# A change to a kernel

A Trainium2 kernel in Tile. Each change is traced through the code before it is run; then its result is given, and at the end why.

## The inputs

From the reference program:

~~~python
D_MODEL = 1024
BATCH = 1
SEQ = 512
DEPTH = 2
A_PATTERNS = ((128, 1), (512, 4), (2048, 16))
A_GROUPS = 3
A_HEADS = 8
A_HEAD_DIM = 64
A_WIDTH = A_HEADS * A_HEAD_DIM
A_BLOCK = 128
M_HEADS = 16
M_Q_LORA = 256
M_KV_LORA = 128
M_NOPE = 64
M_ROPE = 32
M_V = 64
M_WIDTH = M_HEADS * M_V
ROPE_THETA = 10000.0
Q_BLOCK = 128
REL_BUCKETS = 32
REL_MAX_DIST = 2048
N_BIAS_HEADS = A_GROUPS * A_HEADS
EPS = 1e-6
NEG_INF = -1e30
SPLIT_SIZES = (3 * A_GROUPS * A_WIDTH, A_WIDTH, M_Q_LORA, M_KV_LORA, M_ROPE, M_WIDTH, 2 * D_MODEL)
D_IN = sum(SPLIT_SIZES)
SPLIT_IDX = tuple(sum(SPLIT_SIZES[:i + 1]) for i in range(len(SPLIT_SIZES) - 1))
kernel_name = 'hybrid_dilated_mla_gated_block'
_drawn_inputs = setup_inputs
def setup_inputs(seed: int = 0) -> dict:
    key = jax.random.key(seed)
    ks = jax.random.split(key, 16)
    n = jax.random.normal
    f32 = jnp.float32
    x = n(ks[0], (BATCH, SEQ, D_MODEL), f32)
    c = n(ks[1], (BATCH, D_MODEL), f32)
    positions = jnp.broadcast_to(jnp.arange(SEQ, dtype=jnp.int32)[None], (BATCH, SEQ))
    w_ada = n(ks[2], (DEPTH, D_MODEL, 3 * D_MODEL), f32) * (0.5 * D_MODEL ** -0.5)
    b_ada = n(ks[3], (DEPTH, 3 * D_MODEL), f32) * 0.01
    norm_g = 1.0 + 0.01 * n(ks[4], (DEPTH, D_MODEL), f32)
    w_in = n(ks[5], (DEPTH, D_MODEL, D_IN), f32) * D_MODEL ** -0.5
    q_norm_g = 1.0 + 0.01 * n(ks[6], (DEPTH, M_Q_LORA), f32)
    w_uq = n(ks[7], (DEPTH, M_Q_LORA, M_HEADS * (M_NOPE + M_ROPE)), f32) * M_Q_LORA ** -0.5
    kv_norm_g = 1.0 + 0.01 * n(ks[8], (DEPTH, M_KV_LORA), f32)
    w_ukv = n(ks[9], (DEPTH, M_KV_LORA, M_HEADS * (M_NOPE + M_V)), f32) * M_KV_LORA ** -0.5
    w_out_a = n(ks[10], (DEPTH, A_WIDTH, D_MODEL), f32) * A_WIDTH ** -0.5
    w_out_b = n(ks[11], (DEPTH, M_WIDTH, D_MODEL), f32) * M_WIDTH ** -0.5
    w_o = n(ks[12], (DEPTH, D_MODEL, D_MODEL), f32) * D_MODEL ** -0.5
    rel_bias = n(ks[13], (REL_BUCKETS, N_BIAS_HEADS), f32) * 0.5
    final_norm_g = 1.0 + 0.01 * n(ks[14], (D_MODEL,), f32)
    return {'x': x, 'c': c, 'positions': positions, 'w_ada': w_ada, 'b_ada': b_ada, 'norm_g': norm_g,
            'w_in': w_in, 'q_norm_g': q_norm_g, 'w_uq': w_uq, 'kv_norm_g': kv_norm_g, 'w_ukv': w_ukv,
            'w_out_a': w_out_a, 'w_out_b': w_out_b, 'w_o': w_o, 'rel_bias': rel_bias, 'final_norm_g': final_norm_g}
def setup_inputs(seed=0):
    import zlib
    import numpy as np
    out = dict(_drawn_inputs(seed))
    spreads = {}
    factors = {'b_ada': 8.0,
     'norm_g': 8.0,
     'q_norm_g': 8.0,
     'w_uq': 2.794,
     'kv_norm_g': 8.0,
     'rel_bias': 4.104,
     'final_norm_g': 5.751}
    for name, (base, spread) in spreads.items():
        noise = np.random.default_rng([zlib.crc32(name.encode()), seed]).standard_normal(out[name].shape)
        drawn = base * np.exp(spread * noise) if base else spread * noise
        out[name] = __import__('jax').numpy.asarray(drawn.astype(out[name].dtype))
    for name, factor in factors.items():
        out[name] = (out[name] * factor).astype(out[name].dtype)
    return out
~~~

## The kernel

This version passes the check below. Parts that the changes do not touch are left out, as marked.

~~~python
import math
from contextlib import ExitStack
import numpy as np
import concourse.bass as bass
import concourse.tile as tile
from concourse import mybir
from concourse._compat import with_exitstack
F32 = mybir.dt.float32
F32R = mybir.dt.float32r
I32 = mybir.dt.int32
AF = mybir.ActivationFunctionType
ALU = mybir.AluOpType
D = 1024
S = 512
DEPTH = 2
NT = 4
KC = 8
REL_BUCKETS = 32
REL_MAX_DIST = 2048
EPS = 1e-6
NEG = -1e30
MAGIC = 12582912.0
SA = 0.125
COL_Q, COL_K, COL_V = 0, 1536, 3072
COL_AZ = 4608
COL_CQ = 5120
COL_CKV = 5376
COL_KR = 5504
COL_MZ = 5536
COL_GATE = 6560
UW = 384
BW = UW + 512
INV_FREQ = [float.fromhex(t) for t in (
# ... lines 34 to 37 left out
C_EYE, C_MASK, C_SEL, C_FREQ, C_SGN, C_W = 0, 128, 640, 768, 769, 770
def _t5_bucket(dist):
    exact = REL_BUCKETS // 2
    d = np.maximum(dist, 1).astype(np.float32)
    large = exact + (np.log(d / np.float32(exact)) / np.float32(math.log(REL_MAX_DIST / exact))
                     * np.float32(REL_BUCKETS - exact)).astype(np.int32)
    return np.where(dist < exact, dist, np.minimum(large, REL_BUCKETS - 1))
def _split12(v, n):
    out = []
    for _ in range(n - 1):
        m, e = math.frexp(v)
        p = math.ldexp(math.floor(m * 4096.0), e - 12)
        out.append(p)
        v -= p
    out.append(float(np.float32(v)))
    return out
def _consts():
# ... lines 55 to 59 left out
    m = np.arange(128)
    c[:64, C_SEL:C_SEL + 128] = (r[:, None] % 32 == m[None, :] % 32)
    c[:64, C_FREQ] = np.array(INV_FREQ, np.float32)[r % 16]
    c[:64, C_SGN] = np.where((r >= 32) & (r < 48), -1.0, 1.0)
    oh = np.zeros((REL_BUCKETS, BW), np.float32)
    bm = np.zeros((24, BW), np.float32)
    for e in range(UW):
        j = 255 - e
        if 0 <= j <= 128:
            oh[_t5_bucket(np.array(j)), e] = 1.0
        else:
            bm[:, e] = NEG
    for g in (1, 2):
        for e in range(256):
            delta = 127 - e
            x = UW + 256 * (g - 1) + e
            if delta >= 0 and (g == 1 or delta % 4 == 0):
                oh[_t5_bucket(np.array(4 * delta)), x] = 1.0
            else:
                bm[:, x] = NEG
    return c, oh, bm
def f32(ap):
    return ap.bitcast(F32)
@with_exitstack
def trunk(ctx, tc, x, c, positions, w_ada, b_ada, norm_g, w_in, q_norm_g, w_uq, kv_norm_g, w_ukv,
          w_out_a, w_out_b, w_o, rel_bias, final_norm_g, cst, ohb, bmask, out):
    nc = tc.nc
    V, A, G, T = nc.vector, nc.scalar, nc.gpsimd, nc.tensor
    dma = nc.sync.dma_start
    cp = ctx.enter_context(tc.tile_pool(name="cp", bufs=1))
    sb = ctx.enter_context(tc.tile_pool(name="sb", bufs=1))
    dp = ctx.enter_context(tc.tile_pool(name="dp", bufs=1, space=bass.MemoryType.DRAM))
    ps = ctx.enter_context(tc.tile_pool(name="ps", bufs=1, space=bass.MemoryType.PSUM))
    BUFS = dict(hTh=8, hTl=8, stage=3, wh=3, wl=3, qh=4, ql=4, kh=4, kl=4, v=12, lat=6, p=8, ph=3, pl=3,
                pth=3, ptl=3, zs=2, yy=2, gt=1, bias=3, acc=2, ahl=1)
    cnt = [0]
    def nm(s):
        cnt[0] += 1
        return f"{s}_{cnt[0]}"
    def t2(tag, dt=F32, shape=(128, 512)):
        return sb.tile(list(shape), dt, tag=tag, name=nm(tag), bufs=BUFS[tag])
    def small(shape, tag, bufs=2, dt=F32):
        return sb.tile(list(shape), dt, tag=tag, name=nm(tag), bufs=bufs)
    def bank(tag, dt=F32):
        return ps.tile([128, 512], dt, tag=tag, name=nm(tag), bufs=dict(pj=2, s=3, t=2, o=1)[tag])
    def mm(o, l, r, start, stop):
        T.matmul(o, l, r, start=start, stop=stop, skip_group_check=True)
    cs = cp.tile([128, C_W], F32, name="cs")
    dma(cs, cst)
    eye = cs[:, C_EYE:C_EYE + 128]
    mask = cs[:, C_MASK:C_MASK + 512]
    eye_r = cp.tile([128, 128], F32R, name="eye_r")
    V.tensor_copy(eye_r, eye)
    sel_r = cp.tile([64, 128], F32R, name="sel_r")
    V.tensor_copy(sel_r, cs[:64, C_SEL:C_SEL + 128])
    one_f = t2("acc", F32, (128, 128))
    V.memset(one_f, 1.0)
    one_r = cp.tile([128, 128], F32R, name="one_r")
    V.tensor_copy(one_r, one_f)
    one2 = one_r[:, 0:2]
    def col8(src, n):
        t = cp.tile([128, n], F32, name=nm("col"))
        dma(t, src.rearrange("(k p) -> p k", p=128))
        return t
    c_raw = col8(c[0], KC)
    cact = cp.tile([128, KC], F32, name="cact")
    A.activation(cact, c_raw, AF.Tanh, scale=0.5)
    V.tensor_scalar(cact, cact, 1.0, 0.5, ALU.add, ALU.mult)
    V.tensor_tensor(cact, cact, c_raw, ALU.mult)
    chl = cp.tile([128, KC, 2], F32R, name="chl")
    A.activation(chl[:, :, 0], cact, AF.Copy)
    V.tensor_tensor(chl[:, :, 1], cact, f32(chl[:, :, 0]), ALU.subtract)
    def split(dst_h, dst_l, src, lo=None):
        A.activation(dst_h, src, AF.Copy)
        (lo or G).tensor_tensor(dst_l, src, f32(dst_h), ALU.subtract)
    def load_w(src, nk, cols):
        st = sb.tile([128, 1024], F32, tag="stage", name=nm("stage"), bufs=BUFS["stage"])
        st = st[:, :nk * cols].rearrange("p (k c) -> p k c", k=nk)
        dma(st, src.rearrange("(k p) c -> p k c", p=128))
        return st
    def wpair(nk, cols):
        return tuple(sb.tile([128, 1024], F32R, tag=t, name=nm(t), bufs=BUFS[t])[:, :nk * cols]
                     .rearrange("p (k c) -> p k c", k=nk) for t in ("wh", "wl"))
    def wload(src, nk, cols):
        st = load_w(src, nk, cols)
        w = wpair(nk, cols)
        split(*w, st)
        return w
    def proj(o, w, rhs, nk, first=True):
        wh, wl = w
        for k in range(nk):
            xh, xl = rhs[k]
            mm(o, wh[:, k, :], xh, first and k == 0, False)
            mm(o, wl[:, k, :], xh, False, False)
            mm(o, wh[:, k, :], xl, False, k == nk - 1)
    def ada_cols(l, c0, dst, bcol, on_pe=False):
        st = load_w(w_ada[l][:, c0:c0 + 128], KC, 128)
        pj = bank("pj")
        if on_pe:
            wh, wl = wpair(KC, 128)
            split(wh, wl, st)
            for k in range(KC):
                mm(pj[:, 0:2], wh[:, k, :], chl[:, k, :], k == 0, False)
                mm(pj[:, 0:2], wl[:, k, :], chl[:, k, :], False, k == KC - 1)
            t = small([128, 2], "adt")
            V.tensor_copy(t, pj[:, 0:2])
            V.scalar_tensor_tensor(dst, t[:, 0:1], t[:, 1:2], bcol, ALU.add, ALU.add)
            return
        acc = t2("acc", F32, (128, 128))
        V.tensor_scalar(acc, st[:, 0, :], cact[:, 0:1], None, ALU.mult)
        for k in range(1, KC):
            V.scalar_tensor_tensor(acc, st[:, k, :], cact[:, k:k + 1], acc, ALU.mult, ALU.add)
        hl = t2("ahl", F32R, (128, 256))
        split(hl[:, :128], hl[:, 128:], acc)
        mm(pj[:, 0:2], hl[:, :128], one2, True, False)
        mm(pj[:, 0:2], hl[:, 128:], one2, False, True)
        V.tensor_tensor(dst, pj[:, 0:1], bcol, ALU.add)
    def rsqrt(v, n):
# ... lines 178 to 184 left out
        for _ in range(4):
# ... lines 186 to 188 left out
        return y
    def mean_sq_bc(tiles_groups, denoms):
        st = bank("pj")
        first = True
        ng = len(tiles_groups)
        for g, tiles in enumerate(tiles_groups):
            for i, xt in enumerate(tiles):
                sq = t2("p")
                V.tensor_tensor(sq, xt, xt, ALU.mult)
                sh, sl = t2("ph", F32R), t2("pl", F32R)
                split(sh, sl, sq)
                for t in range(NT):
                    o = st[:, 2 * (g * NT + t):2 * (g * NT + t) + 2]
                    mm(o, sh[:, 128 * t:128 * t + 128], one2, first, False)
                    mm(o, sl[:, 128 * t:128 * t + 128], one2, False, i == len(tiles) - 1)
                    first = False
        n = NT * ng
        v = small([128, n], "ms")
        for g in range(ng):
            V.tensor_scalar(v[:, g * NT:(g + 1) * NT],
                            st[:, 2 * g * NT:2 * (g + 1) * NT].rearrange("p (n t) -> p n t", t=2)[:, :, 0],
                            1.0 / denoms[g], EPS, ALU.mult, ALU.add)
        r = rsqrt(v, n)
        res = []
        for g in range(ng):
            bc = bank("pj")
            dh, dl = t2("ph", F32R), t2("pl", F32R)
            for t in range(NT):
                sl_ = slice(128 * t, 128 * t + 128)
                rc = r[:, g * NT + t:g * NT + t + 1]
                A.activation(dh[:, sl_], eye, AF.Copy, scale=rc)
                V.scalar_tensor_tensor(dl[:, sl_], eye, rc, f32(dh[:, sl_]), ALU.mult, ALU.subtract)
                mm(bc[:, sl_], one_r, dh[:, sl_], t == 0, False)
                mm(bc[:, sl_], one_r, dl[:, sl_], False, True)
            res.append(bc)
        return res
    def make_h(xT, Ac, Bc):
        bc, = mean_sq_bc([xT], [D])
        res = []
        for k in range(KC):
            u = t2("p")
            V.tensor_tensor(u, xT[k], bc, ALU.mult)
            hh, hl = t2("hTh", F32R), t2("hTl", F32R)
            A.activation(hh, u, AF.Identity, scale=Ac[:, k:k + 1], bias=Bc[:, k:k + 1])
            V.tensor_scalar(u, u, Ac[:, k:k + 1], Bc[:, k:k + 1], ALU.mult, ALU.add)
            G.tensor_tensor(hl, u, f32(hh), ALU.subtract)
            res.append((hh, hl))
        return res
    def ada_AB(l, first=False):
        ng = col8(norm_g[l], KC)
        bs = col8(b_ada[l][0:2 * D], 2 * KC)
        Ac = cp.tile([128, KC], F32, name=nm("Ac"))
        Bc = cp.tile([128, KC], F32, name=nm("Bc"))
        for i in range(KC):
            ada_cols(l, D + 128 * i, Ac[:, i:i + 1], bs[:, KC + i:KC + i + 1])
            V.scalar_tensor_tensor(Ac[:, i:i + 1], Ac[:, i:i + 1], 1.0, ng[:, i:i + 1], ALU.add, ALU.mult)
            ada_cols(l, 128 * i, Bc[:, i:i + 1], bs[:, i:i + 1], on_pe=first)
        return Ac, Bc
    def ada_gate(l):
        Gc = cp.tile([128, KC], F32, name=nm("Gc"))
        bs = col8(b_ada[l][2 * D:], KC)
        for i in range(KC):
            ada_cols(l, 2 * D + 128 * i, Gc[:, i:i + 1], bs[:, i:i + 1])
        V.tensor_scalar(Gc, Gc, 0.25, None, ALU.mult)
        return Gc
    XTAGS = ["qh", "ql", "kh", "kl"] * 2
    xT = [t2(t) for t in XTAGS]
    for t in range(NT):
        xs = sb.tile([128, 1024], F32, tag="stage", name=nm("stage"), bufs=BUFS["stage"])
        dma(xs, x[0, 128 * t:128 * t + 128, :])
        xh, xl = (a[:, 0, :] for a in wpair(1, D))
        split(xh, xl, xs)
        for k4 in range(2):
            pj = bank("pj")
            for i in range(4):
                k = 4 * k4 + i
                mm(pj[:, 128 * i:128 * i + 128], xh[:, 128 * k:128 * k + 128], eye_r, i == 0, False)
                mm(pj[:, 128 * i:128 * i + 128], xl[:, 128 * k:128 * k + 128], eye_r, False, True)
            for i in range(4):
                e = V.tensor_copy if i % 2 else A.copy
                e(xT[4 * k4 + i][:, 128 * t:128 * t + 128], pj[:, 128 * i:128 * i + 128])
    AB0 = ada_AB(0, True)
    bvec = dp.tile([24, BW], F32, name="bvec")
    btile = dp.tile([8, 128, 512], F32, name="btile")
    def build_bias():
        oh = sb.tile([128, 1024], F32, tag="stage", name=nm("stage"), bufs=BUFS["stage"])[:REL_BUCKETS, :BW]
        bm = sb.tile([128, 1024], F32, tag="stage", name=nm("stage"), bufs=BUFS["stage"])[:24, :BW]
        dma(oh, ohb)
        dma(bm, bmask)
        rb = cp.tile([REL_BUCKETS, 24], F32, name="rb")
        dma(rb, rel_bias)
        V.tensor_scalar(rb, rb, 1.0 / SA, None, ALU.mult)
        for c0 in range(0, BW, 512):
            n = min(512, BW - c0)
            pj = bank("pj")
            mm(pj[:24, :n], rb, oh[:, c0:c0 + n], True, True)
            V.tensor_tensor(bm[:, c0:c0 + n], bm[:, c0:c0 + n], pj[:24, :n], ALU.add)
        dma(bvec, bm)
        bv = bvec[:, :]
        for pq in range(4):
            src = bass.AP(tensor=bv.tensor, offset=bv.offset + 127 - pq, ap=[[BW, 8], [-4, 32], [1, 256]])
            dma(btile[:, 32 * pq:32 * pq + 32, 0:256], src)
        for g in (1, 2):
            src = bass.AP(tensor=bv.tensor, offset=bv.offset + 8 * g * BW + UW + 256 * (g - 1) + 127,
                          ap=[[BW, 8], [-1, 128], [1, 128]])
            dma(btile[:, :, 128 + 128 * g:256 + 128 * g], src)
    build_bias()
    TQe = cp.tile([128, 512], F32, name="TQe")
    TQo = cp.tile([128, 512], F32, name="TQo")
    def build_rope():
        pi_ = t2("yy", I32)
        dma(pi_[:64, :], positions[0:1, :].to_broadcast([64, S]))
        pos = t2("zs")[:64, :]
        V.tensor_copy(pos, pi_[:64, :])
        fr = cs[:64, C_FREQ:C_FREQ + 1]
        r = t2("yy")[:64, :]
        V.tensor_scalar(r, pos, fr, None, ALU.mult)
        e = t2("zs")[:64, :]
        k = t2("p")[:64, :]
        u = t2("p")[:64, :]
        big = _split12(2.0 * math.pi * 2048.0, 4)
        two = _split12(2.0 * math.pi, 4)
        G.memset(e, 0.0)
        for period, parts in ((2.0 * math.pi * 2048.0, big), (2.0 * math.pi, two)):
            V.tensor_scalar(k, r, 1.0 / period, None, ALU.mult)
            V.tensor_scalar(k, k, MAGIC, None, ALU.add)
            V.tensor_scalar(k, k, -MAGIC, None, ALU.add)
            for i, pt in enumerate(parts):
                V.tensor_scalar(u, k, -pt, None, ALU.mult)
                dst = r if i < 2 else e
                V.tensor_tensor(dst, dst, u, ALU.add)
        V.tensor_tensor(r, r, e, ALU.add)
        ab = t2("p")[:64, :]
        A.activation(ab[:32, :], r[:32, :], AF.Abs)
        V.tensor_scalar(ab[:32, :], ab[:32, :], -1.0, math.pi / 2, ALU.mult, ALU.add)
        lim = 3.1415925
        V.tensor_scalar(ab[32:64, :], r[32:64, :], lim, -lim, ALU.min, ALU.max)
        A.activation(TQo[:64, :], ab, AF.Sin, scale=cs[:64, C_SGN:C_SGN + 1])
        G.memset(TQo[64:128, :], 1.0)
        G.memset(TQe[0:64, :], 1.0)
        V.tensor_copy(TQe[64:128, :], TQo[0:64, :])
    xd = dp.tile([KC, 128, 512], F32, name="xd")
    yd = dp.tile([12, 128, 512], F32, name="yd")
    gd = dp.tile([16, 128, 512], F32, name="gd")
    def perm(ap, p):
        return ap.rearrange("d (t q a) -> d q t a", t=4, q=4)[:, p]
    def phase(ap, p):
        return ap.rearrange("d (i q) -> d q i", q=4)[:, p]
    def layer(l, xT, Ac, Bc, hooks):
        w = w_in[l]
        for k in range(KC):
            dma(xd[k], xT[k])
        hT = make_h(xT, Ac, Bc)
        xT.clear()
        def proj_tiles(col, cols, use):
            for i in range(cols // 128):
                wt = wload(w[:, col + 128 * i:col + 128 * i + 128], KC, 128)
                pj = bank("pj")
                proj(pj, wt, hT, KC)
                use(i, pj)
        def zgate(col):
            out_ = []
            def use(i, pj):
                z = t2("zs")
                A.activation(z, pj, AF.Tanh, scale=0.5)
                V.scalar_tensor_tensor(z, z, 1.0, pj, ALU.add, ALU.mult)
                out_.append(z)
            proj_tiles(col, 256, use)
            return out_
        def a_qk(j):
            res = []
            for g in range(3):
                pair = []
                for nm_, base in (("q", COL_Q), ("k", COL_K)):
                    col = base + 512 * g + 128 * j
                    wt = wload(w[:, col:col + 128], KC, 128)
                    pj = bank("pj")
                    proj(pj, wt, hT, KC)
                    h, lo = t2(nm_ + "h", F32R), t2(nm_ + "l", F32R)
                    src, dh, dl = pj, h, lo
                    if g > 0:
                        src = pj.rearrange("d (i q) -> d q i", q=4)
                        dh, dl = (a.rearrange("d (q i) -> d q i", q=4) for a in (h, lo))
                    elif nm_ == "q":
                        src = pj.rearrange("d (t a q) -> d t q a", t=4, q=4)
                        dh, dl = (a.rearrange("d (t q a) -> d t q a", t=4, q=4) for a in (h, lo))
                    A.activation(dh, src, AF.Copy)
                    V.tensor_tensor(dl, src, f32(dh), ALU.subtract)
                    pair.append((h, lo))
                res.append(pair)
            return res
        def v_evac(pj, n):
            v = t2("v", F32R)
            src = pj[:, :64 * n].rearrange("p (i e c) -> p i e c", e=2, c=64)
            b = v[:, :128 * n]
            hi = bass.AP(tensor=b.tensor, offset=b.offset, ap=[list(b.ap[0]), [256, n // 2], [192, 2], [1, 64]])
            lo0 = b[:, 64:128 * n]
            lo = bass.AP(tensor=b.tensor, offset=lo0.offset, ap=[list(b.ap[0]), [256, n // 2], [64, 2], [1, 64]])
            A.activation(hi, src, AF.Copy)
            V.tensor_tensor(lo, src, f32(hi), ALU.subtract)
            return v
        def a_v(half):
            res = []
            for g in range(3):
                col = COL_V + 512 * g + 256 * half
                ws = [wload(w[512 * i:512 * i + 512, col:col + 256], 4, 256) for i in range(2)]
                vt = []
                for t in range(NT):
                    pj = bank("pj")
                    o = pj[:, :256]
                    for k in range(KC):
                        xh, xl = hT[k]
                        wh, wl = ws[k // 4]
                        if g == 0:
                            ah, al = xh[:, 128 * t:128 * t + 128], xl[:, 128 * t:128 * t + 128]
                        else:
                            ah, al = phase(xh, t), phase(xl, t)
                        mm(o, ah, wh[:, k % 4, :], k == 0, False)
                        mm(o, al, wh[:, k % 4, :], False, False)
                        mm(o, ah, wl[:, k % 4, :], False, k == KC - 1)
                    vt.append(v_evac(pj, 4))
                res.append(vt)
            return res
        G0_BLOCKS = ((1, 0, 0, 256), (2, 0, 256, 256), (3, 1, 0, 256), (0, 1, 256, 128))
        def a_scores(j, e, qk, stat):
            r0 = slice(64 * e, 64 * e + 64)
            bt = t2("bias")
# ... lines 416 to 418 left out
            def scores(o, g, qsl, ksl):
                (qh, ql), (kh, kl) = qk[g]
                mm(o, qsl(qh)[r0], ksl(kh)[r0], True, False)
                mm(o, qsl(qh)[r0], ksl(kl)[r0], False, False)
                mm(o, qsl(ql)[r0], ksl(kh)[r0], False, True)
# ... lines 424 to 452 left out
            return pp
        def swap_blocks(dst, src):
            for qb in range(4):
                for p in range(4):
                    V.tensor_copy(dst[32 * p:32 * p + 32, :, qb], src[32 * qb:32 * qb + 32, :, p])
        def a_factors(stat):
# ... lines 459 to 471 left out
            M = small([128, 2, 4], "M")
# ... lines 473 to 477 left out
            L = small([128, 2, 2, 4], "L")
# ... lines 479 to 492 left out
        evac_flip = [0]
        def evac(dst, src):
            evac_flip[0] ^= 1
            if evac_flip[0]:
                A.activation(dst, f32(src), AF.Copy)
            else:
                V.tensor_copy(dst, f32(src))
        def scaled_split(p, blocks):
            h, lo = t2("ph", F32R), t2("pl", F32R)
            for c0, n, f in blocks:
                sl = slice(c0, c0 + n)
                A.activation(h[:, sl], p[:, sl], AF.Copy, scale=f)
                V.scalar_tensor_tensor(lo[:, sl], p[:, sl], f, f32(h[:, sl]), ALU.mult, ALU.subtract)
            return h, lo
        def transposed(srcs):
            res = []
            n = 128 * len(srcs)
            for i, tag in enumerate(("pth", "ptl")):
                tp = bank("t", F32R)
                for b, s in enumerate(srcs):
                    T.transpose(tp[:, 128 * b:128 * b + 128], s[i], eye_r)
                pt = t2(tag, F32R)
                evac(pt[:, :n], tp[:, :n])
                res.append(pt)
            return res
        def cols(hl, c0):
            return tuple(a[:, c0:c0 + 128] for a in hl)
        def a_pv(e, pp, f0, f12, vt, hh):
            o = bank("o")
            vs = slice(128 * hh, 128 * hh + 128)
            def pv(osl, vtile, ptiles, c0, n, first, last):
                mm(osl, vtile[:, vs], ptiles[0][:, c0:c0 + n], first, False)
                mm(osl, vtile[:, vs], ptiles[1][:, c0:c0 + n], False, last)
# ... lines 526 to 529 left out
            pa = transposed([own[0], prev[1], own[1], prev[2]])
            pv(o[:, 0:256], vt[0][0], pa, 0, 256, True, False)
            pv(o[:, 128:384], vt[0][1], pa, 256, 256, False, False)
            pb = transposed([own[2], prev[3], own[3]])
            pv(o[:, 256:512], vt[0][2], pb, 0, 256, False, False)
            pv(o[:, 384:512], vt[0][3], pb, 256, 128, False, False)
            for g in (1, 2):
                hl = scaled_split(pp[1 + g], [(128 * p, 128, f12[:, g - 1, p:p + 1]) for p in range(4)])
                pt = transposed([cols(hl, 128 * p) for p in range(4)])
                for p in range(4):
                    pv(perm(o, p), vt[g][p], pt, 128 * p, 128, False, g == 2 and p == 3)
            return o
        def o_evac(y, e, o, reorder=False):
            d, r = (slice(0, 64), slice(64, 128)) if e == 0 else (slice(64, 128), slice(0, 64))
            yo, oa, ob = y[d, :], o[d, :], o[r, :]
            if reorder:
                yo = yo.rearrange("d (t a q) -> d t q a", t=4, q=4)
                oa, ob = (a.rearrange("d (t q a) -> d t q a", t=4, q=4) for a in (oa, ob))
            A.activation(yo, ob, AF.Copy)
            V.tensor_tensor(yo, oa, yo, ALU.add)
        def a_attn(j, qk, vt, z):
            stat = (small([128, 2, 4], "m0"), small([128, 2, 4], "l0"),
                    small([128, 2, 2, 4], "m12"), small([128, 2, 2, 4], "l12"))
            y = t2("yy")
            pps = [a_scores(j, e, qk, stat) for e in range(2)]
            f0, f12 = a_factors(stat)
            for e in range(2):
                o = a_pv(e, pps[e], f0[:, e], f12[:, :, e], vt, 2 * (j % 2) + e)
                o_evac(y, e, o, True)
            G.tensor_tensor(y, y, z, ALU.mult)
            dma(yd[j], y)
        qk = a_qk(0)
        vt = a_v(0)
        z = zgate(COL_AZ)
        for j in range(4):
            a_attn(j, qk, vt, z[j % 2])
            if j < 3:
                qk = a_qk(j + 1)
            if j == 1:
                vt = a_v(1)
                z = zgate(COL_AZ + 256)
            hooks(f"a{j}")
        lat = []
        def lat_use(i, pj):
            t = t2("p")
            V.tensor_copy(t, pj)
            lat.append(t)
        proj_tiles(COL_CQ, 256, lat_use)
        proj_tiles(COL_CKV, 128, lat_use)
        gq = small([128, 2], "gq")
        dma(gq, q_norm_g[l].rearrange("(k p) -> p k", p=128))
        gkv = small([128, 1], "gkv")
        dma(gkv, kv_norm_g[l].rearrange("(k p) -> p k", p=128))
        bcs = mean_sq_bc([lat[0:2], lat[2:3]], [256, 128])
        latr = []
        for i in range(3):
            u = lat[i]
            V.scalar_tensor_tensor(u, u, gq[:, i:i + 1] if i < 2 else gkv, bcs[0 if i < 2 else 1], ALU.mult, ALU.mult)
            h, lo = t2("lat", F32R), t2("lat", F32R)
            split(h, lo, u)
            latr.append((h, lo))
        cqT, ckvT = latr[:2], latr[2:]
        st = load_w(w[:, COL_KR:COL_KR + 32], KC, 32)
        kwh, kwl = wpair(KC, 64)
        for d0, s0, n in ((0, 0, 32), (32, 16, 16), (48, 0, 16)):
            split(kwh[:, :, d0:d0 + n], kwl[:, :, d0:d0 + n], st[:, :, s0:s0 + n])
        pj = bank("pj")
        proj(pj[:64, :], (kwh, kwl), hT, KC)
        tk = t2("p")
        V.tensor_tensor(tk[:64, :], pj[:64, :], TQo[:64, :], ALU.mult)
        th, tl = t2("ph", F32R), t2("pl", F32R)
        split(th[:64, :], tl[:64, :], tk[:64, :])
        pj = bank("pj")
        mm(pj, sel_r, th[:64, :], True, False)
        mm(pj, sel_r, tl[:64, :], False, True)
        K = [(t2("kh", F32R), t2("kl", F32R)) for _ in range(4)]
        for e in range(4):
            d = slice(64, 128) if e % 2 == 0 else slice(0, 64)
            A.activation(K[e][0][d, :], pj[d, :], AF.Copy)
            V.tensor_tensor(K[e][1][d, :], pj[d, :], f32(K[e][0][d, :]), ALU.subtract)
        def m_weights(q):
            st = load_w(w_uq[l][:, 384 * q:384 * q + 384], 2, 384)
            uh, ul = (a[:, 0, :] for a in wpair(1, 1024))
            for k in range(2):
                sv = st[:, k, :].rearrange("p (i e c) -> p i e c", e=2, c=96)
                def put(off, pstep, s0, n):
                    dst = []
                    for ut in (uh, ul):
                        b = ut[:, 512 * k + off:]
                        dst.append(bass.AP(tensor=b.tensor, offset=b.offset, ap=[list(b.ap[0]), [256, 2], [pstep, 2], [1, n]]))
                    split(dst[0], dst[1], sv[:, :, :, s0:s0 + n])
                put(0, 192, 0, 64)
                put(64, 64, 64, 32)
                put(96, 64, 80, 16)
                put(112, 64, 64, 16)
            st2 = load_w(w_ukv[l][:, 512 * q:512 * q + 512], 1, 512)
            kh, kl = t2("bias", F32R), t2("bias", F32R)
            split(*(a.rearrange("p (s h c) -> p h s c", s=2, c=64) for a in (kh, kl)),
                  st2[:, 0, :].rearrange("p (h s c) -> p h s c", s=2, c=64))
            return uh, ul, kh, kl
        def m_v(kh, kl):
            vts = []
            ch, cl = ckvT[0]
            vh, vl = kh[:, 256:512], kl[:, 256:512]
            for t in range(NT):
                sl = slice(128 * t, 128 * t + 128)
                pj = bank("pj")
                o = pj[:, :256]
                mm(o, ch[:, sl], vh, True, False)
                mm(o, cl[:, sl], vh, False, False)
                mm(o, ch[:, sl], vl, False, True)
                vts.append(v_evac(pj, 4))
            return vts
        def m_k(i, kh, kl):
            ch, cl = ckvT[0]
            wh, wl = kh[:, 128 * i:128 * i + 128], kl[:, 128 * i:128 * i + 128]
            pj = bank("pj")
            mm(pj, wh, ch, True, False)
            mm(pj, wl, ch, False, False)
            mm(pj, wh, cl, False, True)
            for e in range(2):
                d = slice(0, 64) if e == 0 else slice(64, 128)
                kh_, kl_ = K[2 * i + e]
                A.activation(kh_[d, :], pj[d, :], AF.Copy)
                V.tensor_tensor(kl_[d, :], pj[d, :], f32(kh_[d, :]), ALU.subtract)
# ... lines 655 to 668 left out
        M_BLOCKS = ((3, 0, 0), (2, 1, 0), (0, 1, 384), (1, 2, 0))
        MS = float(np.float32(96.0 ** -0.5))
        def m_head(q, vts, hh):
            qh, ql = q
            kh, kl = K[hh]
            m = small([128, 4], "mm")
            ls = small([128, 4], "ml_")
            nms = small([128, 4], "mn_")
            sp = [bank("s") for _ in range(3)]
            pp = [t2("p") for _ in range(3)]
            for qb, pc, c0 in M_BLOCKS:
                n = 128 * qb + 128
                o = sp[pc][:, c0:c0 + n]
                qs = slice(128 * qb, 128 * qb + 128)
                mm(o, qh[:, qs], kh[:, :n], True, False)
                mm(o, qh[:, qs], kl[:, :n], False, False)
                mm(o, ql[:, qs], kh[:, :n], False, True)
                pt = pp[pc][:, c0:c0 + n]
                V.tensor_tensor_reduce(pt, o, mask[:, 512 - n:512], 1.0, -3e38, ALU.add, ALU.max, m[:, qb:qb + 1])
                V.tensor_scalar(nms[:, qb:qb + 1], m[:, qb:qb + 1], -MS, None, ALU.mult)
                A.activation(pt, pt, AF.Exp, bias=nms[:, qb:qb + 1], scale=MS, accum_out=ls[:, qb:qb + 1])
            V.reciprocal(ls, ls)
            pcs = [scaled_split(pp[i], [(c0, 128 * qb + 128, ls[:, qb:qb + 1]) for qb, pc, c0 in M_BLOCKS if pc == i])
                   for i in range(3)]
            at = {qb: (pcs[pc], c0) for qb, pc, c0 in M_BLOCKS}
            o = bank("o")
            vs = slice(128 * hh, 128 * hh + 128)
            for kb in range(4):
                n = 512 - 128 * kb
                pt = transposed([cols(at[qb][0], at[qb][1] + 128 * kb) for qb in range(kb, 4)])
                mm(o[:, 128 * kb:], vts[kb][:, vs], pt[0][:, :n], kb == 0, False)
                mm(o[:, 128 * kb:], vts[kb][:, vs], pt[1][:, :n], False, kb == 3)
            return o
        for q in range(4):
            uh, ul, kh, kl = m_weights(q)
            vts = m_v(kh, kl)
            z = zgate(COL_MZ + 256 * q)
            for i in range(2):
                m_k(i, kh, kl)
                y = t2("yy")
                for e in range(2):
                    qt = m_q(i, e, uh, ul)
                    o = m_head(qt, vts, 2 * i + e)
                    o_evac(y, e, o)
                G.tensor_tensor(y, y, z[i], ALU.mult)
                dma(yd[4 + 2 * q + i], y)
            hooks(f"m{q}")
        for ct in range(16):
            col = COL_GATE + 128 * (ct // 2) + D * (ct % 2)
            pj = bank("pj")
            proj(pj, wload(w[:, col:col + 128], KC, 128), hT, KC)
            g = t2("gt")
            A.activation(g, pj, AF.Tanh, scale=0.5)
            dma(gd[ct], g)
        tags = ["v"] * 12 + ["lat"] * 6 + ["qh", "ql", "kh", "kl"] + ["qh", "ql"]
        yr = []
        for i in range(12):
            y = t2("p")
            dma(y, yd[i])
            h, lo = t2(tags[2 * i], F32R), t2(tags[2 * i + 1], F32R)
            split(h, lo, y)
            yr.append((h, lo))
        yar, ymr = yr[:4], yr[4:]
        mr = []
        mtags = ["pth", "ptl"] * 3 + ["ph", "pl"] * 3 + ["p"] * 4
        for c2 in range(4):
            parts = []
            for a, wv, yv, tag in ((0, w_out_a, yar, "zs"), (1, w_out_b, ymr, "yy")):
                gs = []
                for i in range(2):
                    col = 256 * c2 + 128 * i
                    g = t2(tag)
                    dma(g, gd[2 * (2 * c2 + i) + a])
                    pj = bank("pj")
                    proj(pj, wload(wv[l][:, col:col + 128], len(yv), 128), yv, len(yv))
                    V.scalar_tensor_tensor(g, g, 1.0, pj, ALU.add, ALU.mult)
                    gs.append(g)
                parts.append(gs)
            for i in range(2):
                G.tensor_tensor(parts[0][i], parts[0][i], parts[1][i], ALU.add)
                ct = 2 * c2 + i
                h, lo = t2(mtags[2 * ct], F32R), t2(mtags[2 * ct + 1], F32R)
                split(h, lo, parts[0][i])
                mr.append((h, lo))
        xn = []
        Gc = hooks("gate")
        for ct in range(KC):
            xo = t2("bias")
            dma(xo, xd[ct])
            pj = bank("pj")
            proj(pj, wload(w_o[l][:, 128 * ct:128 * ct + 128], KC, 128), mr, KC)
            xt = t2(XTAGS[ct])
            V.scalar_tensor_tensor(xt, pj, Gc[:, ct:ct + 1], xo, ALU.mult, ALU.add)
            xn.append(xt)
        return xn
    ABs = {0: AB0}
    gates = {}
    for l in range(DEPTH):
        def hooks(where, l=l):
            if where == "a0" and l == 0:
                build_rope()
            if where == "a1":
                gates[l] = ada_gate(l)
            if where == "m1" and l + 1 < DEPTH:
                ABs[l + 1] = ada_AB(l + 1)
            if where == "gate":
                return gates[l]
        xT = layer(l, xT, ABs[l][0], ABs[l][1], hooks)
    gf = col8(final_norm_g, KC)
    bc, = mean_sq_bc([xT], [D])
    us = []
    ftags = ["v"] * 16
    for k in range(KC):
        u = t2("p")
        V.scalar_tensor_tensor(u, xT[k], gf[:, k:k + 1], bc, ALU.mult, ALU.mult)
        h, lo = t2("hTh", F32R), t2("hTl", F32R)
        split(h, lo, u)
        us.append((h, lo))
    for t in range(NT):
        for k4 in range(2):
            pj = bank("pj")
            for i in range(4):
                h, lo = us[4 * k4 + i]
                o = pj[:, 128 * i:128 * i + 128]
                mm(o, h[:, 128 * t:128 * t + 128], eye_r, i == 0, False)
                mm(o, lo[:, 128 * t:128 * t + 128], eye_r, False, True)
            ot = t2("p")
            V.tensor_copy(ot, pj)
            dma(out[0, 128 * t:128 * t + 128, 512 * k4:512 * k4 + 512], ot)
NAMES = ("x", "c", "positions", "w_ada", "b_ada", "norm_g", "w_in", "q_norm_g", "w_uq", "kv_norm_g", "w_ukv",
         "w_out_a", "w_out_b", "w_o", "rel_bias", "final_norm_g")
def kernel(**inputs):
    import concourse.bacc as bacc
    from concourse.bass_utils import run_bass_kernel_spmd
    cst, ohb, bm = _consts()
    feeds = {n: np.ascontiguousarray(inputs[n]) for n in NAMES}
    feeds.update(cst=cst, ohb=ohb, bmask=bm)
    nc = bacc.Bacc("TRN2", target_bir_lowering=False, num_devices=1)
    args = [nc.dram_tensor(f"in_{n}", a.shape, mybir.dt.from_np(a.dtype), kind="ExternalInput").ap()
            for n, a in feeds.items()]
    out = nc.dram_tensor("out_0", (1, S, D), F32, kind="ExternalOutput").ap()
    with tile.TileContext(nc, schedule_with_timeline_sim=True) as tc:
        trunk(tc, *args, out)
    r = run_bass_kernel_spmd(nc, [{f"in_{n}": a for n, a in feeds.items()}], core_ids=[0])
    return r.results[0]["out_0"]
~~~

## The check

Each version is built for the chip and then run in the instruction-level simulator with its race detector on. The run must end, and the outputs must be finite and agree with the reference within bounds. A version can fail by a data race, a semaphore race, a deadlock, NaN or inf, wrong values, a read of memory that it has not written, or a refusal by the build. The simulator fills memory that was never written with NaN and refuses most reads of bytes that still belong to an earlier tile. Tile gives a tile its slot at its first write; tiles of one tag take their slots in the order in which the code first writes them, while other ready work may be reordered; a deadlock over slots is found when the kernel is built.

## Change 1, to the kernel above

~~~diff
--- before.py
+++ after.py
@@ -90,7 +90,7 @@
     sb = ctx.enter_context(tc.tile_pool(name="sb", bufs=1))
     dp = ctx.enter_context(tc.tile_pool(name="dp", bufs=1, space=bass.MemoryType.DRAM))
     ps = ctx.enter_context(tc.tile_pool(name="ps", bufs=1, space=bass.MemoryType.PSUM))
-    BUFS = dict(hTh=8, hTl=8, stage=3, wh=3, wl=3, qh=4, ql=4, kh=4, kl=4, v=12, lat=6, p=8, ph=3, pl=3,
+    BUFS = dict(hTh=8, hTl=8, stage=3, wh=3, wl=3, qh=4, ql=4, kh=4, kl=4, v=12, lat=7, p=8, ph=3, pl=3,
                 pth=3, ptl=3, zs=2, yy=2, gt=1, bias=3, acc=2, ahl=1)
     cnt = [0]
     def nm(s):
@@ -104,24 +104,29 @@
         return ps.tile([128, 512], dt, tag=tag, name=nm(tag), bufs=dict(pj=2, s=3, t=2, o=1)[tag])
     def mm(o, l, r, start, stop):
         T.matmul(o, l, r, start=start, stop=stop, skip_group_check=True)
-    cs = cp.tile([128, C_W], F32, name="cs")
-    dma(cs, cst)
-    eye = cs[:, C_EYE:C_EYE + 128]
-    mask = cs[:, C_MASK:C_MASK + 512]
+    rows = sb.tile([128, 128], F32, tag="acc", name="rows", bufs=BUFS["acc"])
+    R_C, R_B, R_N, R_F, R_Q, R_KV, R_END = 0, 8, 56, 72, 80, 84, 86
+    dma(rows[R_C:R_B, :], c[0].rearrange("(k p) -> k p", p=128))
+    eye_t = cp.tile([128, 128], F32, name="eye")
+    dma(eye_t, cst[:, C_EYE:C_EYE + 128])
+    dma(rows[R_B:R_N, :], b_ada.rearrange("l (k p) -> (l k) p", p=128))
+    dma(rows[R_N:R_F, :], norm_g.rearrange("l (k p) -> (l k) p", p=128))
+    dma(rows[R_F:R_Q, :], final_norm_g.rearrange("(k p) -> k p", p=128))
+    dma(rows[R_Q:R_KV, :], q_norm_g.rearrange("l (k p) -> (l k) p", p=128))
+    dma(rows[R_KV:R_END, :], kv_norm_g)
+    eye = eye_t[:, :]
     eye_r = cp.tile([128, 128], F32R, name="eye_r")
     V.tensor_copy(eye_r, eye)
-    sel_r = cp.tile([64, 128], F32R, name="sel_r")
-    V.tensor_copy(sel_r, cs[:64, C_SEL:C_SEL + 128])
+    colps = bank("t")
+    T.transpose(colps[:, :R_END], rows[:R_END, :], eye[:R_END, :R_END])
+    vec = cp.tile([128, R_END], F32, name="vec")
+    V.tensor_copy(vec, colps[:, :R_END])
+    c_raw = vec[:, R_C:R_B]
     one_f = t2("acc", F32, (128, 128))
     V.memset(one_f, 1.0)
     one_r = cp.tile([128, 128], F32R, name="one_r")
     V.tensor_copy(one_r, one_f)
     one2 = one_r[:, 0:2]
-    def col8(src, n):
-        t = cp.tile([128, n], F32, name=nm("col"))
-        dma(t, src.rearrange("(k p) -> p k", p=128))
-        return t
-    c_raw = col8(c[0], KC)
     cact = cp.tile([128, KC], F32, name="cact")
     A.activation(cact, c_raw, AF.Tanh, scale=0.5)
     V.tensor_scalar(cact, cact, 1.0, 0.5, ALU.add, ALU.mult)
@@ -235,22 +240,22 @@
             res.append((hh, hl))
         return res
     def ada_AB(l, first=False):
-        ng = col8(norm_g[l], KC)
-        bs = col8(b_ada[l][0:2 * D], 2 * KC)
+        ng = vec[:, R_N + KC * l:R_N + KC * l + KC]
+        bs = vec[:, R_B + 24 * l:R_B + 24 * l + 16]
         Ac = cp.tile([128, KC], F32, name=nm("Ac"))
         Bc = cp.tile([128, KC], F32, name=nm("Bc"))
-        for i in range(KC):
+        def step(i):
             ada_cols(l, D + 128 * i, Ac[:, i:i + 1], bs[:, KC + i:KC + i + 1])
             V.scalar_tensor_tensor(Ac[:, i:i + 1], Ac[:, i:i + 1], 1.0, ng[:, i:i + 1], ALU.add, ALU.mult)
             ada_cols(l, 128 * i, Bc[:, i:i + 1], bs[:, i:i + 1], on_pe=first)
-        return Ac, Bc
+        return Ac, Bc, step
     def ada_gate(l):
         Gc = cp.tile([128, KC], F32, name=nm("Gc"))
-        bs = col8(b_ada[l][2 * D:], KC)
-        for i in range(KC):
+        bs = vec[:, R_B + 24 * l + 16:R_B + 24 * l + 24]
+        def step(i):
             ada_cols(l, 2 * D + 128 * i, Gc[:, i:i + 1], bs[:, i:i + 1])
-        V.tensor_scalar(Gc, Gc, 0.25, None, ALU.mult)
-        return Gc
+            V.tensor_scalar(Gc[:, i:i + 1], Gc[:, i:i + 1], 0.25, None, ALU.mult)
+        return Gc, step
     XTAGS = ["qh", "ql", "kh", "kl"] * 2
     xT = [t2(t) for t in XTAGS]
     for t in range(NT):
@@ -268,6 +273,13 @@
                 e = V.tensor_copy if i % 2 else A.copy
                 e(xT[4 * k4 + i][:, 128 * t:128 * t + 128], pj[:, 128 * i:128 * i + 128])
     AB0 = ada_AB(0, True)
+    for i in range(KC):
+        AB0[2](i)
+    cs = cp.tile([128, C_W - 128], F32, name="cs")
+    dma(cs, cst[:, 128:])
+    mask = cs[:, C_MASK - 128:C_MASK + 384]
+    sel_r = cp.tile([64, 128], F32R, name="sel_r")
+    V.tensor_copy(sel_r, cs[:64, C_SEL - 128:C_SEL])
     bvec = dp.tile([24, BW], F32, name="bvec")
     btile = dp.tile([8, 128, 512], F32, name="btile")
     def build_bias():
@@ -296,16 +308,16 @@
     TQe = cp.tile([128, 512], F32, name="TQe")
     TQo = cp.tile([128, 512], F32, name="TQo")
     def build_rope():
-        pi_ = t2("yy", I32)
+        pi_ = t2("pth", I32)
         dma(pi_[:64, :], positions[0:1, :].to_broadcast([64, S]))
-        pos = t2("zs")[:64, :]
+        pos = t2("ptl")[:64, :]
         V.tensor_copy(pos, pi_[:64, :])
-        fr = cs[:64, C_FREQ:C_FREQ + 1]
-        r = t2("yy")[:64, :]
+        fr = cs[:64, C_FREQ - 128:C_FREQ - 127]
+        r = t2("pth")[:64, :]
         V.tensor_scalar(r, pos, fr, None, ALU.mult)
-        e = t2("zs")[:64, :]
-        k = t2("p")[:64, :]
-        u = t2("p")[:64, :]
+        e = t2("ptl")[:64, :]
+        k = t2("ph")[:64, :]
+        u = t2("pl")[:64, :]
         big = _split12(2.0 * math.pi * 2048.0, 4)
         two = _split12(2.0 * math.pi, 4)
         G.memset(e, 0.0)
@@ -318,12 +330,12 @@
                 dst = r if i < 2 else e
                 V.tensor_tensor(dst, dst, u, ALU.add)
         V.tensor_tensor(r, r, e, ALU.add)
-        ab = t2("p")[:64, :]
+        ab = t2("ph")[:64, :]
         A.activation(ab[:32, :], r[:32, :], AF.Abs)
         V.tensor_scalar(ab[:32, :], ab[:32, :], -1.0, math.pi / 2, ALU.mult, ALU.add)
         lim = 3.1415925
         V.tensor_scalar(ab[32:64, :], r[32:64, :], lim, -lim, ALU.min, ALU.max)
-        A.activation(TQo[:64, :], ab, AF.Sin, scale=cs[:64, C_SGN:C_SGN + 1])
+        A.activation(TQo[:64, :], ab, AF.Sin, scale=cs[:64, C_SGN - 128:C_SGN - 127])
         G.memset(TQo[64:128, :], 1.0)
         G.memset(TQe[0:64, :], 1.0)
         V.tensor_copy(TQe[64:128, :], TQo[0:64, :])
@@ -334,7 +346,7 @@
         return ap.rearrange("d (t q a) -> d q t a", t=4, q=4)[:, p]
     def phase(ap, p):
         return ap.rearrange("d (i q) -> d q i", q=4)[:, p]
-    def layer(l, xT, Ac, Bc, hooks):
+    def layer(l, xT, Ac, Bc):
         w = w_in[l]
         for k in range(KC):
             dma(xd[k], xT[k])
@@ -558,55 +570,46 @@
                 o_evac(y, e, o, True)
             G.tensor_tensor(y, y, z, ALU.mult)
             dma(yd[j], y)
-        qk = a_qk(0)
-        vt = a_v(0)
-        z = zgate(COL_AZ)
-        for j in range(4):
-            a_attn(j, qk, vt, z[j % 2])
-            if j < 3:
-                qk = a_qk(j + 1)
-            if j == 1:
-                vt = a_v(1)
-                z = zgate(COL_AZ + 256)
-            hooks(f"a{j}")
-        lat = []
-        def lat_use(i, pj):
-            t = t2("p")
-            V.tensor_copy(t, pj)
-            lat.append(t)
-        proj_tiles(COL_CQ, 256, lat_use)
-        proj_tiles(COL_CKV, 128, lat_use)
-        gq = small([128, 2], "gq")
-        dma(gq, q_norm_g[l].rearrange("(k p) -> p k", p=128))
-        gkv = small([128, 1], "gkv")
-        dma(gkv, kv_norm_g[l].rearrange("(k p) -> p k", p=128))
-        bcs = mean_sq_bc([lat[0:2], lat[2:3]], [256, 128])
-        latr = []
-        for i in range(3):
-            u = lat[i]
-            V.scalar_tensor_tensor(u, u, gq[:, i:i + 1] if i < 2 else gkv, bcs[0 if i < 2 else 1], ALU.mult, ALU.mult)
-            h, lo = t2("lat", F32R), t2("lat", F32R)
-            split(h, lo, u)
-            latr.append((h, lo))
-        cqT, ckvT = latr[:2], latr[2:]
-        st = load_w(w[:, COL_KR:COL_KR + 32], KC, 32)
-        kwh, kwl = wpair(KC, 64)
-        for d0, s0, n in ((0, 0, 32), (32, 16, 16), (48, 0, 16)):
-            split(kwh[:, :, d0:d0 + n], kwl[:, :, d0:d0 + n], st[:, :, s0:s0 + n])
-        pj = bank("pj")
-        proj(pj[:64, :], (kwh, kwl), hT, KC)
-        tk = t2("p")
-        V.tensor_tensor(tk[:64, :], pj[:64, :], TQo[:64, :], ALU.mult)
-        th, tl = t2("ph", F32R), t2("pl", F32R)
-        split(th[:64, :], tl[:64, :], tk[:64, :])
-        pj = bank("pj")
-        mm(pj, sel_r, th[:64, :], True, False)
-        mm(pj, sel_r, tl[:64, :], False, True)
-        K = [(t2("kh", F32R), t2("kl", F32R)) for _ in range(4)]
-        for e in range(4):
-            d = slice(64, 128) if e % 2 == 0 else slice(0, 64)
-            A.activation(K[e][0][d, :], pj[d, :], AF.Copy)
-            V.tensor_tensor(K[e][1][d, :], pj[d, :], f32(K[e][0][d, :]), ALU.subtract)
+        def m_latents():
+            lat = []
+            def lat_use(i, pj):
+                t = t2("p")
+                V.tensor_copy(t, pj)
+                lat.append(t)
+            proj_tiles(COL_CQ, 256, lat_use)
+            proj_tiles(COL_CKV, 128, lat_use)
+            gq = vec[:, R_Q + 2 * l:R_Q + 2 * l + 2]
+            gkv = vec[:, R_KV + l:R_KV + l + 1]
+            bcs = mean_sq_bc([lat[0:2], lat[2:3]], [256, 128])
+            latr = []
+            for i in range(3):
+                u = lat[i]
+                V.scalar_tensor_tensor(u, u, gq[:, i:i + 1] if i < 2 else gkv, bcs[0 if i < 2 else 1], ALU.mult, ALU.mult)
+                h, lo = t2("lat", F32R), t2("lat", F32R)
+                split(h, lo, u)
+                latr.append((h, lo))
+            st = load_w(w[:, COL_KR:COL_KR + 32], KC, 32)
+            kwh, kwl = wpair(KC, 64)
+            for d0, s0, n in ((0, 0, 32), (32, 16, 16), (48, 0, 16)):
+                split(kwh[:, :, d0:d0 + n], kwl[:, :, d0:d0 + n], st[:, :, s0:s0 + n])
+            pj = bank("pj")
+            proj(pj[:64, :], (kwh, kwl), hT, KC)
+            tk = t2("p")
+            V.tensor_tensor(tk[:64, :], pj[:64, :], TQo[:64, :], ALU.mult)
+            th, tl = t2("ph", F32R), t2("pl", F32R)
+            split(th[:64, :], tl[:64, :], tk[:64, :])
+            pj = bank("pj")
+            mm(pj, sel_r, th[:64, :], True, False)
+            mm(pj, sel_r, tl[:64, :], False, True)
+            krf = t2("lat")
+            V.tensor_copy(krf, pj)
+            return latr[:2], latr[2:], krf
+        def m_keysets(krf):
+            K = [(t2("kh", F32R), t2("kl", F32R)) for _ in range(4)]
+            for e in range(4):
+                d = slice(64, 128) if e % 2 == 0 else slice(0, 64)
+                split(K[e][0][d, :], K[e][1][d, :], krf[d, :])
+            return K
         def m_weights(q):
             st = load_w(w_uq[l][:, 384 * q:384 * q + 384], 2, 384)
             uh, ul = (a[:, 0, :] for a in wpair(1, 1024))
@@ -699,6 +702,22 @@
                 mm(o[:, 128 * kb:], vts[kb][:, vs], pt[0][:, :n], kb == 0, False)
                 mm(o[:, 128 * kb:], vts[kb][:, vs], pt[1][:, :n], False, kb == 3)
             return o
+        qk = a_qk(0)
+        vt = a_v(0)
+        z = zgate(COL_AZ)
+        if l == 0:
+            build_rope()
+        a_attn(0, qk, vt, z[0])
+        qk = a_qk(1)
+        a_attn(1, qk, vt, z[1])
+        vt = a_v(1)
+        z = zgate(COL_AZ + 256)
+        qk = a_qk(2)
+        cqT, ckvT, krf = m_latents()
+        a_attn(2, qk, vt, z[0])
+        qk = a_qk(3)
+        a_attn(3, qk, vt, z[1])
+        K = m_keysets(krf)
         for q in range(4):
             uh, ul, kh, kl = m_weights(q)
             vts = m_v(kh, kl)
@@ -712,7 +731,6 @@
                     o_evac(y, e, o)
                 G.tensor_tensor(y, y, z[i], ALU.mult)
                 dma(yd[4 + 2 * q + i], y)
-            hooks(f"m{q}")
         for ct in range(16):
             col = COL_GATE + 128 * (ct // 2) + D * (ct % 2)
             pj = bank("pj")
@@ -731,7 +749,11 @@
         yar, ymr = yr[:4], yr[4:]
         mr = []
         mtags = ["pth", "ptl"] * 3 + ["ph", "pl"] * 3 + ["p"] * 4
+        Gc, gate_step = ada_gate(l)
+        AB = ada_AB(l + 1) if l + 1 < DEPTH else None
         for c2 in range(4):
+            for i in range(2):
+                gate_step(2 * c2 + i)
             parts = []
             for a, wv, yv, tag in ((0, w_out_a, yar, "zs"), (1, w_out_b, ymr, "yy")):
                 gs = []
@@ -751,8 +773,9 @@
                 split(h, lo, parts[0][i])
                 mr.append((h, lo))
         xn = []
-        Gc = hooks("gate")
         for ct in range(KC):
+            if AB is not None:
+                AB[2](ct)
             xo = t2("bias")
             dma(xo, xd[ct])
             pj = bank("pj")
@@ -760,21 +783,11 @@
             xt = t2(XTAGS[ct])
             V.scalar_tensor_tensor(xt, pj, Gc[:, ct:ct + 1], xo, ALU.mult, ALU.add)
             xn.append(xt)
-        return xn
-    ABs = {0: AB0}
-    gates = {}
+        return xn, AB
+    AB = AB0
     for l in range(DEPTH):
-        def hooks(where, l=l):
-            if where == "a0" and l == 0:
-                build_rope()
-            if where == "a1":
-                gates[l] = ada_gate(l)
-            if where == "m1" and l + 1 < DEPTH:
-                ABs[l + 1] = ada_AB(l + 1)
-            if where == "gate":
-                return gates[l]
-        xT = layer(l, xT, ABs[l][0], ABs[l][1], hooks)
-    gf = col8(final_norm_g, KC)
+        xT, AB = layer(l, xT, AB[0], AB[1])
+    gf = vec[:, R_F:R_Q]
     bc, = mean_sq_bc([xT], [D])
     us = []
     ftags = ["v"] * 16
~~~

### Trace

1. Hunks in diff order.
 - `lat=6` becomes 7 (2 KiB more).
 - The setup gains `rows` (tag `acc`, 2 slots), `eye_t`, one transpose into a `t` bank, and `vec` [128, 86]. `col8` goes.
 - `ada_AB` and `ada_gate` slice `vec` and return a `step`.
 - `cs` shrinks to 642 columns and moves after AB0, with shifted indices.
 - `build_rope` uses `pth`, `ptl`, `ph` and `pl` instead of `yy`, `zs` and `p`.
 - `layer` loses `hooks`. The latent code becomes `m_latents`, with `krf` in `lat`, and `m_keysets` builds K from it.
 - The attention loop is unrolled, with `m_latents` before `a_attn(2)`.
 - Gate steps go into the `c2` loop, and the next layer's ada steps into the `w_o` loop.
 - The final gain comes from `vec`.

2. Row arithmetic of `rows`. `c[0]` gives 1024/128 = 8 rows, 0..7. `b_ada` gives 2*24 = 48, 8..55. `norm_g` gives 16, 56..71. `final_norm_g` gives 8, 72..79. `q_norm_g` gives 2*2 = 4, 80..83. `kv_norm_g` gives 2, 84..85. The sum is 86 = `R_END`. In `"l (k p) -> (l k) p"` the strides merge, since a layer of `b_ada` is 24 rows of 128. Partitions 86..127 stay unwritten; does anything read them? `T.transpose(colps[:, :R_END], rows[:R_END, :], eye[:R_END, :R_END])` contracts over 86 partitions only, so no NaN enters.

3. Legality of that transpose. Input [86, 128] is F32, identity [86, 86] is F32, output [128, 86] is F32 in PSUM, 344 bytes in one bank. The Trainium skill's transpose is `out = in.T @ identity` into PSUM in the input dtype, which these operands meet. `colps` is evacuated by VectorE, which may read PSUM. The bank belongs to tag `t` (2 slots) and is freed after that copy; totals stay pj 2 + s 3 + t 2 + o 1 = 8 banks.

4. `vec` slices. For l=0, `bs` is columns 8..23: `bs[:, i]` is b_ada block i and `bs[:, KC + i]` is block 8+i, matching the old `b_ada[l][0:2 * D]`. For l=1 it is 32..47. The gate slice is 24..31 or 48..55, blocks 16..23. `ng` is 56..63 or 64..71. `gq` at l=1 is 82..83, `gkv` 85, `gf` 72..79. Column order after the transpose is k, with p on partitions, the same as `(k p) -> p k`. All agree.

5. Are the `acc` slots safe at the start? First writes are `rows`, then `one_f`, then the first ada accumulator. That third tile needs a slot that `rows` or `one_f` frees: the transpose that reads `rows` depends only on DMAs and `eye_t`, and `one_f` is last read by the copy into `one_r`. No cycle forms.

6. Shifted constants. `cst[:, 128:]` starts at old column 128. `mask` is 0..511, sel is `640-128 = 512` to `C_SEL = 640`, FREQ is 640..640, SGN 641..641, width 642. Each is in bounds and right. Does anything printed read `cs` before its DMA? `eye`, `eye_r` and `one_r` do not use it; the AB0 steps use `cact`, `chl`, `one2` and stages only. Lines of `a_scores`, `a_factors` and `m_q` are left out, so their reads cannot be seen; no printed line uses old offsets.

7. `build_rope` is now between `zgate(COL_AZ)` and `a_attn(0)`, with both `zs` slots holding z. The old tags would have wanted `zs` there; the new ones do not. `pth`: `pi_`, `r` (2 of 3). `ptl`: `pos`, `e` (2 of 3). `ph`: `k`, `ab` (2 of 3). `pl`: `u`. Nobody else holds these at that point, because `make_h` has finished with its `ph`/`pl`. `ab` is written on 0..31 by ScalarE and on 32..63 by VectorE before the Sin reads 64 rows. `TQo` and `TQe` are complete before `m_latents` reads `TQo`, and they persist for layer 1.

8. Unrolled attention.
 - j=0 uses z[0], j=1 z[1]; then `a_v(1)` writes 12 `v` tiles in 12 slots, reusing tiles last read by `a_attn(1)`. The new z pair reuses `zs`. Then j=2 uses z[0], j=3 z[1], matching `j % 2`.
 - `a_qk(2)` takes 3 of 4 slots in `qh`, `ql`, `kh`, `kl` and is held across `m_latents`. Does `m_latents` ask for any of these? It uses `p`, `ph`, `pl`, `lat`, `wh`, `wl`, `stage`, `pj`, `ms` and whatever `rsqrt` uses, so not.

9. `p` tag in `m_latents`: three `lat` tiles live, then one `sq` at a time, then `tk`: within 8. The three are last read by `split` into `lat` tag tiles, before `a_attn(2)` claims `p`. Banks: `st`, then two `bc` in `pj` (2); the first `bc` or second waits for `st`, whose reader produces `v` ahead of it. `bcs` are read before the next `pj` is written. This order closes without a loop.

10. `lat` tag: six split tiles plus `krf` is 7 of 7. `krf` is fully written by `V.tensor_copy(krf, pj)`, since `sel_r` gives 128 output partitions by 512. It is read last in `m_keysets`. Later the yr list takes six `lat` tiles; the latents' last readers are the m heads, earlier in code. In layer 1 the seven wait for layer 0's yr readers, also earlier.

11. `m_keysets`: four `kh` and four `kl`, all slots, so qk of j=3 must be free; `a_attn(3)` precedes it. `split(K[e][0][d, :], K[e][1][d, :], krf[d, :])` uses GpSimd for the low part; could it touch PSUM? `krf` is SBUF, which is exactly why the copy exists. Both inputs and the output share partitions `d`. The other halves are filled by `m_k` before `m_head`. `K`, `cqT` and `ckvT` are closure names assigned before the m loop runs, so no unbound name.

12. Gate steps in `c2`: trips 0, 1, 3 handle columns 0-1, 2-3, 6-7; all eight exist before the `w_o` loop reads `Gc[:, ct:ct + 1]`. Each column is scaled by 0.25 once. `ada_cols` takes `stage`, `acc`, `ahl` (1 slot) and `pj`; the mr tiles hold `pth`, `ptl`, `ph`, `pl` and four `p`, disjoint from those. `pj` is first written by the matmul after `hl`, and `hl`'s producers need only stage and acc, so no slot is waited on in a circle.

13. Next-layer steps: ct 0..7 write each Ac and Bc column before `make_h` of layer 1. `first` is False there, so no `wh` pair is used. At l=1 `AB` is None and the loop skips. `return xn, AB` matches the unpacking, and `AB[0]`, `AB[1]` are defined for both layers.

14. Space, in KiB for `sb`: hTh, hTl 32; stage, wh, wl 36; q/k tags 32; v 24; lat 14; p 16; ph, pl, pth, ptl 24; zs, yy 8; gt 2; bias 6; acc 1; ahl 1. Sum 196 KiB = 200704 bytes. `cp`: cs 2568, four 128-wide tiles 2048, vec 344, cact and chl 96, Ac/Bc/Gc 192, rb 96, TQ pair 4096: 9440. Total 210144, before slots are rounded up to 32 bytes, against the roughly 208 KiB that the Trainium skill gives as usable on SBUF; about 2,600 remain. Printed small tags, each slot rounded up to 32 bytes: adt 64, ms 64, mm/ml_/mn_ 192, m0/l0 128, m12/l12 256, M 64, L 128: 896. The unseen ones of `rsqrt` and `a_factors` must stay under about 1,700 bytes; at 64 to 128 bytes a tag that is plausible, though not proved.

15. Weighing. No race, unwritten read or slot cycle has appeared, and the index arithmetic agrees throughout. The riskiest new access is `krf` surviving across two attention blocks, closed by `lat=7` with six other tiles in that tag. The remaining doubt is the SBUF total with hidden small tags, and the hidden lines reading `cs`. The forecast is a pass.

Verdict before the run: it passes the check (chance of passing: 87 in 100).

### Result

The version passed the check.

## Why change 1 passed

A near version deadlocked:

~~~text
DeadlockException: Deadlock detected!
Tile bias_401_2263 (needed by I-2264, InstDMACopy from kernel.py::428) is waiting for a slot of tag 'bias' of pool 'sb' (bufs=3); all of that tag's slots are held by bias_266_1534, bias_277_1609, bias_390_2188.
Tile s_275_1586 (needed by I-1588, InstMatmult from kernel.py::106) is waiting for a slot of tag 's' of pool 'ps' (bufs=3); all of that tag's slots are held by s_269_1538, s_270_1539, s_273_1563.
Tile zs_255_1490 (needed by I-1491, InstTensorCopy from kernel.py::314) is waiting for a slot of tag 'zs' of pool 'sb' (bufs=2); all of that tag's slots are held by zs_248_1451, zs_253_1485.
[cut]
~~~

From that version to this one:

~~~diff
--- before.py
+++ after.py
@@ -309,14 +309,14 @@
     TQo = cp.tile([128, 512], F32, name="TQo")
     def build_rope():
-        pi_ = t2("yy", I32)
+        pi_ = t2("pth", I32)
         dma(pi_[:64, :], positions[0:1, :].to_broadcast([64, S]))
-        pos = t2("zs")[:64, :]
+        pos = t2("ptl")[:64, :]
         V.tensor_copy(pos, pi_[:64, :])
         fr = cs[:64, C_FREQ - 128:C_FREQ - 127]
-        r = t2("yy")[:64, :]
+        r = t2("pth")[:64, :]
         V.tensor_scalar(r, pos, fr, None, ALU.mult)
-        e = t2("zs")[:64, :]
-        k = t2("p")[:64, :]
-        u = t2("p")[:64, :]
+        e = t2("ptl")[:64, :]
+        k = t2("ph")[:64, :]
+        u = t2("pl")[:64, :]
         big = _split12(2.0 * math.pi * 2048.0, 4)
         two = _split12(2.0 * math.pi, 4)
@@ -331,5 +331,5 @@
                 V.tensor_tensor(dst, dst, u, ALU.add)
         V.tensor_tensor(r, r, e, ALU.add)
-        ab = t2("p")[:64, :]
+        ab = t2("ph")[:64, :]
         A.activation(ab[:32, :], r[:32, :], AF.Abs)
         V.tensor_scalar(ab[:32, :], ab[:32, :], -1.0, math.pi / 2, ALU.mult, ALU.add)
~~~

The riskiest place is `build_rope()`, now called after `z = zgate(COL_AZ)` and before `a_attn(0, qk, vt, z[0])`. Both `zs` slots then hold the z pair, and z[0] is last read by `G.tensor_tensor(y, y, z, ALU.mult)` at the end of `a_attn`. The version holds because the rope temporaries take other tags: `pos = t2("ptl")[:64, :]`, `r = t2("pth")[:64, :]`, `k = t2("ph")[:64, :]`. None of these has a holder that waits on the attention.

The near version wrote `pos = t2("zs")[:64, :]`. The message shows it: `zs_255_1490`, needed by I-1491, an `InstTensorCopy`, while `zs_248_1451` and `zs_253_1485` hold both slots. By the line numbers of the second diff, line 314, which the message names (`kernel.py::314`), is `V.tensor_copy(pos, pi_[:64, :])`; the only `zs` tiles written before it are the z pair.

The circle then closes by tag order. z[0] is freed by the product with `y`; `y = t2("yy")` is first written after `r = t2("yy")`; `r` needs `pos`. The score tiles of `a_scores`, whose lines are left out, would likewise queue behind `k = t2("p")` if they take `p`, which fits the waiting `s` and `bias` tiles. The deciding rule, that tiles of one tag are first written in code order, is the stated Tile rule; the message supplies the held slots.

On a chip. No chip run of this version is shown, and a pass in the simulator leaves that open.

The trace in hindsight. The forecast was right. Step 7 decided it: it saw both `zs` slots held and the new tags free, but did not follow the circle through `yy` and `p`, and step 15 ranked `krf` above it. Step 10 is false at "In layer 1 the seven wait for layer 0's yr readers": the yr list takes six `lat` tiles of seven slots, so at most six wait. Step 11's "which is exactly why the copy exists" is a guess; the removed code did the subtraction from `pj` on VectorE. Step 6 is false at "only": the AB0 steps also read `vec`, through `bs` and `ng`, though still not `cs`. Step 14's total recounts (200704 + 9440 = 210144, before each slot is rounded up to 32 bytes), but the step left the unseen small tags of `rsqrt` and `a_factors` open; the result settles that they fit, and that unseen reads of `cs` do no harm.

To carry over. When a helper is moved between a producer of long-held tiles and their last reader, list each tag it takes: a temporary whose tag is full of those tiles, with another temporary that depends on it queued ahead of a tile their reader needs, closes a slot cycle at build time.
